# A change to a kernel

A Trainium2 kernel in raw Bass. Each change is traced through the code before it is run; then its result is given, and at the end why.

## The inputs

From the reference program:

~~~python
D_MODEL = 1024
BATCH = 1
SEQ = 512
DEPTH = 1
HEAD_DIM = 64
N_ATT_HEADS = 12
ATT_WIDTH = N_ATT_HEADS * HEAD_DIM
DILATED_PATTERNS = ((128, 1), (512, 4), (2048, 16))
ATT_BLOCK = 128
SSM_EXPAND = 2
SSM_INNER = SSM_EXPAND * D_MODEL
SSM_HEAD_DIM = 64
SSM_HEADS = SSM_INNER // SSM_HEAD_DIM
SSM_GROUPS = 8
SSM_STATE = 128
SSM_CONV = 4
SSM_CHUNK = 128
CONV_DIM = SSM_INNER + 2 * SSM_GROUPS * SSM_STATE
FFN_HIDDEN = 4 * D_MODEL
N_BRANCHES = 2
IN_SPLITS = (ATT_WIDTH, ATT_WIDTH, ATT_WIDTH, SSM_INNER, CONV_DIM, SSM_HEADS, N_BRANCHES * D_MODEL)
IN_PROJ_WIDTH = sum(IN_SPLITS)
RMS_EPS = 1e-6
D_MIX = D_MODEL
D_CONV = D_MIX // 2
D_RET = D_MIX - D_CONV
N_RET_HEADS = 4
RET_HEAD_DIM = D_RET // N_RET_HEADS
CONV_WIDTH = 31
CHUNK = 128
D_FF = ((8 * D_MODEL // 3 + 255) // 256) * 256
D_PLE = 256
ROPE_BASE = 10000.0
EPS = 1e-6
D_IN = 2 * D_CONV + 4 * D_RET
_drawn_inputs = setup_inputs
def setup_inputs(seed=0):
    out = dict(first_inputs(seed))
    for name, value in second_inputs(seed + 1).items():
        if name != "x":
            out[name + "_2"] = value
    return out
def setup_inputs(seed=0):
    import zlib
    import numpy as np
    out = dict(_drawn_inputs(seed))
    spreads = {}
    factors = {'b_gate': 8.0,
     'mix_pre_norm_2': 6.559,
     'conv_dw_b_2': 22.25,
     'conv_ln_w_2': 46.185,
     'conv_ln_b_2': 46.036,
     'mix_post_norm_2': 33.197,
     'ffn_pre_norm_2': 41.984,
     'ffn_post_norm_2': 174.815,
     'ple_post_norm_2': 200.0}
    for name, (base, spread) in spreads.items():
        noise = np.random.default_rng([zlib.crc32(name.encode()), seed]).standard_normal(out[name].shape)
        drawn = base * np.exp(spread * noise) if base else spread * noise
        out[name] = __import__('jax').numpy.asarray(drawn.astype(out[name].dtype))
    for name, factor in factors.items():
        out[name] = (out[name] * factor).astype(out[name].dtype)
    return out
~~~

## The kernel

This version passes the check below. Parts that the changes do not touch are left out, as marked.

~~~python
from collections import namedtuple
import numpy as np
import concourse.bass as bass
from concourse import mybir
F32 = mybir.dt.float32
F32R = mybir.dt.float32r
ALU = mybir.AluOpType
ACT = mybir.ActivationFunctionType
P = 128
T = 512
D = 1024
C8 = D // P
# ... lines 13 to 20 left out
HPG = S_HEADS // GROUPS
# ... lines 22 to 50 left out
MIX2_ORDER += [(part, h) for h in range(R_HEADS) for part in ("q2", "k2", "v2", "g2")]
# ... lines 52 to 59 left out
CONV_TAPS = [(0, t) for t in range(1, 11)]
CONV_TAPS += [tap for t in range(1, 21) for tap in ((0, t + 10), (1, t))]
CONV_TAPS += [(1, t) for t in range(21, 25)]
CONV_TAPS += [tap for t in range(1, 7) for tap in ((1, t + 24), (2, t))]
CONV_TAPS += [(2, t) for t in range(7, 13)]
CONV_TAPS += [tap for t in range(1, 19) for tap in ((2, t + 12), (3, t))]
CONV_TAPS += [(3, t) for t in range(19, CONV31)]
ROW = {("ret", 0): 0, ("ret", 1): 1, ("ret", 2): 2, "ln": 3, ("ret", 3): 4}
ROW_AT = {n: (8, 12, 48) if n == ROW["ln"] else (0, 4, 40) for n in ROW.values()}
R_BANK, R_OFF = (4, 5, 7, 5), (0, 0, 0, 3 * P)
LAST_TAP = [CONV_TAPS.index((c, CONV31 - 1)) for c in range(D_CONV // P)]
# ... lines 71 to 96 left out
for _name, _n in (("pre1", 8), ("post1", 8), ("fpre1", 8), ("fpost1", 8), ("gate_b", 16), ("ssm_norm", 16),
                  ("d_skip", 16), ("conv4", GROUPS * 4 * (CONV4 + 1)),
                  ("pre2", 8), ("post2", 8), ("fpre2", 8), ("fpost2", 8), ("ple", 8),
                  ("conv31", 4 * (CONV31 + 1)), ("ln_w", 4), ("ln_b", 4),
# ... lines 101 to 140 left out
def block_program(nc, weights, x, p, vectors, constants, att_tables, ret_tables, acs_dram, out):
    base = (nc.sbuf_base + 63) // 64 * 64
    top = [base]
    def place(name, shape, dt=F32, at=None):
        size = 4 * int(np.prod(shape[1:]))
        offset = top[0] if at is None else at
        if at is None:
            top[0] += (size + 31) // 32 * 32
        return nc.alloc_sbuf_tensor_at(name, shape, dt, offset=offset)
# ... lines 150 to 161 left out
    half = place("half", [P, 32])
# ... lines 163 to 165 left out
    tiny = place("tiny", [P, 64])
# ... lines 167 to 172 left out
    work = top[0] + (u_at - top[0]) % 2048
    K = 1024
    y = place("y", [P, 2 * GROUPS, T], at=work)
    y_lo = place("y_lo", [P, 2 * GROUPS, T], F32R, at=work)
    dist = place("dist", [P, 2 * T], at=work)
    bias = place("bias", [P, 2, T], at=work + 4 * K)
    att_hi = place("att_hi", [P, PAIRS, T], F32R, at=work + 8 * K)
    att_lo = place("att_lo", [P, PAIRS, T], F32R, at=work + 20 * K)
    x_hi = place("x_hi", [P, C8, T], F32R, at=work + 8 * K)
    x_lo = [place(f"x_lo{n}", [P, C8 // 2, T], F32R, at=work + (24, 64)[n] * K) for n in range(2)]
    x_factor = place("x_factor", [P, T], at=s_at)
    m_at = work + 32 * K
    att_acc = place("att_acc", [P, C8, T], at=m_at)
    mix_hi = place("mix_hi", [P, C8, T], F32R, at=m_at)
    logits = place("logits", [P, 4, T], at=m_at)
    p_t = place("p_t", [P, 4, QB, P], at=m_at + 8 * K)
    g_at = work + 48 * K
    post = place("post", [P, 8, T], at=g_at)
    hd = place("hd", [P, 8, P], at=g_at + 8 * K)
    acs_h = place("acs_h", [S_HEADS, T], at=g_at + 12 * K)
    zz = place("zz", [P, 4, T], at=g_at + 16 * K)
    y_hi = place("y_hi", [P, 2 * GROUPS, T], F32R, at=g_at)
    xd = place("xd", [P, QB, 2 * P], at=g_at + 24 * K)
    xw = place("xw", [P, QB, 2 * P], at=g_at + 28 * K)
    k_t = [place(f"k_t{n}", [P, T], at=g_at + (24 + 2 * n) * K) for n in range(2)]
    q_t = [place(f"q_t{n}", [P, T], at=g_at + (28 + 2 * n) * K) for n in range(2)]
    tail = g_at + 32 * K
    b_tok = place("b_tok", [P, QB, P], at=tail)
    v_tok = place("v_tok", [P, QB, P], at=tail)
    states = place("states", [P, 3, 2 * P], at=tail + 2 * K)
    v_t = place("v_t", [P, T], at=tail + 2 * K)
    gm = place("gm", [P, QB, P], at=tail + 5 * K)
    mix_lo = [place("mix_lo0", [P, C8 // 2, T], F32R, at=tail), place("mix_lo1", [P, C8 // 2, T], F32R, at=s_at)]
    bc = place("bc", [P, HPG, T], at=xs_at)
    decay = place("decay", [P, HPG, T], at=xs_at + 8 * K)
    th = place("th", [P, 2, T], at=s_at)
    y_g = place("y_g", [P, 2, T], at=s_at + 4 * K)
    v_at = work + 40 * K
    v_hi = place("v_hi", [P, C8, T], F32R, at=v_at)
    v_lo = place("v_lo", [P, C8, T], F32R, at=v_at + 16 * K)
    t_at = work + 72 * K
    tmp = place("tmp", [P, 2, T], at=t_at)
    p_raw = place("p_raw", [P, 2, T], at=t_at + 12 * K)
    wide = place("wide", [P, C8, T], at=v_at + 16 * K)
    ffn_acc = place("ffn_acc", [P, C8, T], at=work)
    glu = place("glu", [P, 8, T], at=v_at)
    cat31 = place("cat31", [P, 4, T + CONV31 - 1], at=work)
    cv = place("cv", [P, 4, T], at=work + 8704)
    rt = place("rt", [P, 6, T], at=work + 17 * K)
    r_at = work + 29 * K
    r_q = place("r_q", [P, T], at=r_at)
    r_k = place("r_k", [P, T], at=r_at + 2 * K)
# ... lines 225 to 230 stand in the diff
    r_vtok = place("r_vtok", [P, QB, P], at=t_at + 8 * K)
    r_s = place("r_s", [P, QB * (QB + 1) // 2 * P], at=t_at + 10 * K)
    r_o = place("r_o", [P, T], at=t_at + 15 * K)
    x_scale = place("x_scale", [P, T], at=t_at + 17 * K)
    S_OFF = [0, 512, 896, 1152]
    early = {}
    for _name, _first, _places in (("ffn", UNIT0["ffn"], (16, 24, 48)), ("mix2", UNIT0["mix2"], (30, 72, 80)),
                                   ("swiglu", UNIT0["swiglu"], (16, 24, 32))):
        for _j, _k in enumerate(_places):
            early[_first + _j] = (place(f"{_name}_hi{_j}", [P, TILES * P], F32R, at=work + _k * K)[:],
                                  place(f"{_name}_lo{_j}", [P, TILES * P], F32R, at=work + (_k + 4) * K)[:])
        for _u, _slot in ((_first + 3, _first % RING), (_first + 4, (_first + 3) % RING)):
            early[_u] = (w_hi[:, _slot, :], w_lo[:, _slot, :])
    def halves(u, slot):
        if isinstance(u, int) and u in early:
            return early[u]
        return w_hi[:, slot, :], w_lo[:, slot, :]
    h_hi = place("h_hi", [P, H2, T], F32R, at=work)
    h_lo = place("h_lo", [P, H2, T], F32R, at=work + 44 * K)
    gate = place("gate", [P, 3, T], at=work + 16 * K)
    gate_t = place("gate_t", [P, 3, T], at=work + 22 * K)
    h_tmp = place("h_tmp", [P, T], at=work + 88 * K)
    h_scale = place("h_scale", [P, T], at=cst_at + 4 * 3 * P)
    pj = place("pj", [P, C8, T], at=work)
    ple_tanh = place("ple_tanh", [P, 2, T], at=t_at)
    ps = [nc.alloc_psum_tensor(f"bank{i}", [P, T], F32) for i in range(8)]
    ms, rb = ps[2], ps[3]
    rb_half = (ps[3][:, 0:H], ps[6][:, H:T])
    rb_last = (ps[3][:, 0:H], ps[4][:, H:T])
    two_tail = [ps[b][:].rearrange("p (a n) -> p a n", a=2) for b in (4, 6)]
    one_tail = [ps[b][:, 0:H] for b in (5, 7)]
    sems = {}
    def sem(name):
        if name not in sems:
            sems[name] = nc.alloc_semaphore(name)
        return sems[name]
    landed = [sem(f"slot_landed{s}") for s in range(RING)]
    x_landed = [sem(f"x_landed{c}") for c in range(C8 // 2)]
    hi_done, lo_done, slot_inside = sem("hi_done"), sem("lo_done"), sem("slot_ended_inside_output")
    out_ready = [sem("out_ready0"), sem("out_ready1"), None, sem("out_ready3"), None, None, None, sem("out_ready7")]
    out_free = [sem("out_free0"), sem("out_free1"), None, sem("out_free3"), None, None, None, sem("out_free7")]
    sq_ready, sq_used = sem("sq_ready"), sem("sq_used")
    var_ready, sd_ready = sem("var_ready"), sem("sd_ready")
    factor_ready, rb_ready = sem("factor_ready"), sem("rb_ready")
    n_ready, u_hi_ready, u_ready = sem("n_ready"), sem("u_hi_ready"), sem("u_ready")
    x_ready = sem("x_ready")
    def v(name, k=0, n=1):
        return vec[:, VEC[name] + k:VEC[name] + k + n]
    def chunk(a, c):
        return a(c) if callable(a) else a[:, c, :]
# ... lines 281 to 298 left out
    with block:
# ... lines 300 to 334 left out
        def _(pool):
# ... lines 336 to 381 left out
            for u in range(mix0, glu1):
                low_halves(u)
                for h in range(R_HEADS):
# ... lines 385 to 390 left out
                    if h < R_HEADS - 2 and u == JOBS["g2", h + 1].unit + RING:
# ... lines 392 to 403 left out
        def _(pe):
# ... lines 405 to 767 left out
            def unit2(name, between={}, apart=0, bank=None):
                job = JOBS[name]
                pe.wait_ge(lo_done, job.unit + 1)
                pe.wait_ge(out_free[job.bank], job.m + 1 - apart)
                for t in range(TILES):
                    if t in between:
                        between[t]()
                    last = exact(ps[job.bank if bank is None else bank][:], job.unit % RING, t, u_hi[:, t, :], u_lo[:, t, :],
                                 t == 0, t == TILES - 1, job.unit)
                last.then_inc(out_ready[job.bank], 1)
# ... lines 778 to 804 left out
            def spread(bank, factor):
                pe.wait_ge(sem("row_factor"), factor + 1)
# ... lines 807 to 810 left out
            def ret_spread(h):
                spread(6, ROW["ret", h]).then_inc(sem("ret_rb"), 1)
            def conv_mean(c0, c1):
                for c in range(c0, c1):
                    pe.wait_ge(sem("conv_done"), max(c + 1, 3))
                    last = mm(ps[2][:], ones, cv[:, c, :], start=(c == 0), stop=(c == 3))
                if c1 == 4:
                    last.then_inc(sem("mean_sum"), 1)
            def conv_squares(c0, c1):
                pe.wait_ge(sem("centred"), 4)
                for c in range(c0, c1):
                    pe.wait_ge(sem("centred_squared"), c + 1)
                    for t in range(QB):
                        last = mm(ps[2][:, t:t + 1], ln_t[:, c, t * P:(t + 1) * P], ones[:, 0:1],
                                  start=(c == 0 and t == 0), stop=(c == 3), skip_group_check=True)
                if c1 == 4:
                    last.then_inc(sem("ln_summed"), 1)
            def out2_chunk(n):
                c = OUT2_CHUNKS[n]
                if c >= 4:
                    pe.wait_ge(sem("ret_split"), c - 3)
                else:
                    pe.wait_ge(sem("conv_split"), c + 1)
                for j in range(3):
                    job = JOBS["out2", j]
                    if n == 0:
                        pe.wait_ge(lo_done, job.unit + 1)
                        if job.bank < 2:
                            pe.wait_ge(out_free[job.bank], job.m + 1)
                        else:
                            pe.wait_ge(sem("conv_done"), 4)
                    last = exact(ps[job.bank][:], job.unit % RING, c, v_hi[:, c, :], v_lo[:, c, :], n == 0, n == C8 - 1)
                    if n == C8 - 1:
                        last.then_inc(out_ready[job.bank], 1)
            four_units(Turn("mix2"), 24, "fpost1")
            unit2(("a", 2), {2: lambda: wide_sum("pre2"), 6: lambda: stat_broadcast(STATS["pre2"][1])}, 2, SIXTH)
            unit2(("b", 2), {}, 2, FIFTH)
            unit2(("a", 3))
            unit2(("b", 3))
            last_head = R_HEADS - 1
            for h in range(R_HEADS):
                unit2(("q2", h), {2: lambda: ret_spread(h - 2)} if h > 1 else {})
                if h:
                    ret_scores(h - 1)
                    values_turn(h - 1)
                unit2(("k2", h))
                if h:
                    ret_values(h - 1)
                unit2(("v2", h))
                if h:
# ... lines 861 to 867 stand in the diff
            conv_squares(0, 2)
            out2_chunk(0)
            conv_squares(2, 4)
            ret_values(last_head)
# ... lines 872 to 881 stand in the diff
                if job.bank < 2:
                    pe.wait_ge(out_free[job.bank], job.m + 1)
                for t in range(TILES):
                    last = exact(ps[job.bank][:], job.unit % RING, t, v_hi[:, t, :], v_lo[:, t, :], t == 0, t == TILES - 1)
                last.then_inc(out_ready[job.bank], 1)
            halved_tail("post2", JOBS["out2", 0].unit, v_hi, v_lo)
            four_units(Turn("swiglu"), 40, "post2")
            apart_unit(Turn("swiglu", 1), 0, FIFTH, {2: lambda: wide_sum("fpre2"),
                                                     6: lambda: stat_broadcast(STATS["fpre2"][1])})
            apart_unit(Turn("swiglu", 1), 1, SIXTH)
            for j in range(2, 4):
                unit(Turn("swiglu", 1), j, j % 2, j // 2, u_hi, u_lo)
            with pe.Fori(2, H2 // 2) as i:
                turn = Turn("swiglu", i)
                for j in range(4):
                    unit(turn, j, j % 2, j // 2, u_hi, u_lo)
            q, k = STATS["fpost2"]
            for i in range(2):
                turn = Turn("down2", i)
                for n in range(4):
                    for s in range(3):
                        chunks = range(s * TILES, min(H2, (s + 1) * TILES))
                        unit(turn, 3 * n + s, n % 2, n // 2, h_hi, h_lo,
                             sem("hidden2_ready") if (i, n) == (0, 0) else None, 0,
                             [(t, c) for t, c in enumerate(chunks)], first=(s == 0), last=(s == 2))
            turn = Turn("ple_proj")
            pe.wait_ge(sem("p_split"), 1)
            for n in range(C8):
                if n == 1:
                    stat_sum(q + C8)
                elif n == 3:
                    stat_broadcast(k)
                bank = n % 2
                if n % 4 == 0:
                    pe.wait_ge(lo_done, turn.unit(n // 4) + 1)
                pe.wait_ge(out_free[bank], turn.out(bank, n // 2) + 1)
                for c in range(2):
                    last = exact(ps[bank][:], turn.slot(n // 4), n % 4 * 2 + c, s_hi[:, c, :], s_lo[:, c, :],
                                 c == 0, c == 1)
                last.then_inc(out_ready[bank], 1)
            keep_clock(3, bank=7, cols=3 * P)
            outputs("ple_gate", WHOLE, u_hi, u_lo, u_ready, 56)
            halved_tail("ple", Turn("ple_gate").unit(0), u_hi, u_lo)
            freed(pe, Turn("ple_gate", 1), 0, 0)
            keep_clock(2, bank=0, cols=3 * P)
            half_sum("ple", 1)
            keep_clock(2, bank=0, cols=3 * P)
            half_spread("ple", 1)
        @block.scalar
        def _(act):
# ... lines 932 to 962 left out
            def load_root_table():
                af(tiny[:, 62:63], tiny[:, 63:64], ACT.Sqrt)
# ... lines 965 to 1003 left out
            def raw_high(c):
                act.wait_ge(x_landed[c // 2], 16 if c >= 2 else 32)
                af(x_hi[:, c, :], xs[:, c, :], ACT.Identity, scale=pre1_w[:, c:c + 1]).then_inc(sem("x_hi_done"), 1)
# ... lines 1007 to 1014 left out
            load_root_table()
# ... lines 1016 to 1047 left out
            def q_in(i):
                evict(("q", i), q_t[i % 2][:], scale=-float(HEAD) ** -0.5)
# ... lines 1050 to 1055 left out
            def exponentials(step):
                n = (step % QB + 1) * P
                for h in range(2):
                    block, b = 2 * (step % 2) + h, (2 * step + h) % 8
                    act.wait_ge(sem("logits_done"), 2 * step + h + 1)
                    af(logits[:, block, 0:n], logits[:, block, 0:n], ACT.Exp, scale=-1.0,
                       bias=tiny[:, 8 + b:9 + b], accum_out=tiny[:, 16 + b:17 + b]).then_inc(sem("exp_done"), 1)
# ... lines 1063 to 1071 left out
            def first_tap(g, j):
# ... lines 1073 to 1081 left out
                af(post[:, 4 * (g % 2) + j, :], ps[job.bank][:], ACT.Identity, scale=vec[:, at + CONV4 - 1:at + CONV4],
                   bias=vec[:, at + CONV4:at + CONV4 + 1]).then_inc(sem("first_tap"), 1)
                refill(group_jobs(g)[j])
            def tanh_conv(g, j):
# ... lines 1086 to 1088 left out
                af(th[:, j % 2, :], post[:, 4 * (g % 2) + j, :], ACT.Tanh, scale=0.5).then_inc(sem("tanh_done"), 1)
            def z_tanh(g, j):
# ... lines 1091 to 1094 left out
                af(zz[:, 2 * (g % 2) + j, :], ps[job.bank][:], ACT.Tanh, scale=0.5).then_inc(sem("z_tanh"), 1)
# ... lines 1096 to 1102 left out
            def decays(g, a):
# ... lines 1104 to 1107 left out
                for h in heads:
                    for c in range(QB):
                        w = slice(c * P, (c + 1) * P)
                        last = af(decay[:, h, w], bc[:, h, w], ACT.Relu, scale=-1.0,
                                  bias=heads_t[:, 1, c, g * HPG + h:g * HPG + h + 1])
                    last.then_inc(sem("decay_gap"), 1)
                for h in heads:
                    act.wait_ge(sem("decay_gap"), g * 4 + h + 1)
                    af(decay[:, h, :], decay[:, h, :], ACT.Exp, scale=-1.0).then_inc(sem("decay_exp"), 1)
# ... lines 1117 to 1132 left out
            for step in range(QB * PAIRS):
# ... lines 1134 to 1155 left out
                if step == 2:
                    act.wait_ge(sem("dt_abs"), 1)
                    af(hd[:, 4, :], hd[:, 3, :], ACT.Exp, scale=-1.0).then_inc(sem("dt_exp"), 1)
# ... lines 1159 to 1227 left out
            def gate_a(c):
# ... lines 1229 to 1234 left out
                af(th[:, c % 2, :], ps[job.bank][:], ACT.Tanh, scale=0.5, bias=half[:, c:c + 1])\
                    .then_inc(out_free[job.bank], 1)
                refill(("ga", c))
            def gate_s(c):
# ... lines 1239 to 1242 left out
                af(sq[:, c % 2, :], ps[job.bank][:], ACT.Tanh, scale=0.5, bias=half[:, C8 + c:C8 + c + 1])\
# ... lines 1244 to 1285 left out
            load_root_table()
# ... lines 1287 to 1293 left out
            def high(name, first_x, h, c):
                act.wait_ge(x_ready, first_x + h * C8 + c + 1)
                af(u_hi[:, c, HALF[h]], xs[:, c, HALF[h]], ACT.Identity, scale=v(name, c)).then_inc(u_hi_ready, 1)
# ... lines 1297 to 1352 left out
            def glu_value(n):
                job = JOBS["a", n]
                act.wait_ge(out_ready[job.bank], job.m + 1)
                af(glu[:, 2 * n, :], ps[{1: THIRD, 2: SIXTH}.get(n, job.bank)][:], ACT.Copy, scale=0.5)\
# ... lines 1357 to 1384 left out
            load_root_table()
# ... lines 1386 to 1407 left out
            def glu_tanh(n):
                act.wait_ge(out_free[JOBS["b", n].bank], JOBS["b", n].m + 2)
                af(glu[:, 2 * n + 1, :], glu[:, 2 * n + 1, :], ACT.Tanh, scale=0.5).then_inc(sem("glu_tanh"), 1)
            def conv_seed(c):
# ... lines 1412 to 1414 left out
                af(ps[2 + c % 2][:], cat31[:, c, 0:T], ACT.Identity, scale=conv_weight(c, 0)).then_inc(sem("conv_seeded"), 1)
            def conv_out(c):
                act.wait_ge(sem("tap_done"), LAST_TAP[c] + 1)
                af(cv[:, c, :], ps[2 + c % 2][:], ACT.Identity, bias=conv_weight(c, CONV31)).then_inc(sem("conv_done"), 1)
# ... lines 1419 to 1432 left out
            def gate_tanh(h):
                job = JOBS["g2", h]
# ... lines 1435 to 1437 left out
                af(r_o[:], r_g[:, h % 2, :], ACT.Tanh, scale=0.5).then_inc(sem("r_g_tanh"), 1)
# ... lines 1439 to 1448 left out
            def row_root(n):
                act.wait_ge(sem("row_var"), n + 1)
                var, sd, _ = ROW_AT[n]
                af(tiny[:, sd:sd + QB], tiny[:, var:var + QB], ACT.Sqrt).then_inc(sem("row_sd"), 1)
            def ret_high(h):
                act.wait_ge(sem("ret_normed"), h + 1)
                af(v_hi[:, h + 4, :], r_o[:], ACT.Copy).then_inc(sem("ret_hi"), 1)
            glu_tanh(0)
            act.wait_ge(out_ready[JOBS["a", 2].bank], JOBS["a", 2].m + 1)
            refill(("b", 1))
            conv_seed(0)
            glu_value(2)
            refill(("a", 2))
            glu_tanh(1)
            conv_seed(1)
            refill(("b", 2))
            glu_value(3)
            refill(("a", 3))
            glu_tanh(2)
            refill(("b", 3))
            glu_tanh(3)
            for h in range(R_HEADS):
                head_in("q2", h, r_q)
                if h:
                    values_by_token(h - 1)
                head_in("k2", h, r_k)
                swapped(h)
                if h == 1:
                    conv_out(0)
                    conv_seed(2)
                if h:
                    ret_square(h - 1)
                if h == 3:
                    conv_out(2)
                head_in("v2", h, r_v)
                if h == 3:
                    load_root_table()
                if h:
                    row_root(ROW["ret", h - 1])
                if h < 3:
                    refill(("g2", h))
                if h:
                    ret_high(h - 1)
                if h == 1:
                    conv_out(1)
                    conv_seed(3)
                if h < 3:
                    gate_tanh(h)
            last_head = R_HEADS - 1
            conv_out(3)
            refill(("g2", last_head))
            for c in range(4):
                act.wait_ge(sem("centred"), c + 1)
                af(ln_t[:, c, :], cv[:, c, :], ACT.Square).then_inc(sem("centred_squared"), 1)
            values_by_token(last_head)
# ... lines 1504 to 1528 stand in the diff
                act.wait_ge(out_ready[job.bank], job.m + 1)
                if c < 4:
                    refill(("out2", c))
                square(q + c, c, ps[job.bank][:])
                af(y_u[:, c, :], ps[job.bank][:], ACT.Copy).then_inc(out_free[job.bank], 1)
                if c == 3:
                    for early_unit in range(3):
                        early_split("swiglu", early_unit)
            early_split("swiglu", 3)
            load_root_table()
            two_ready("post2", 0)
            square_two("post2", 0, two_tail[0])
            copy_two("post2", 0)
            one_ready("post2", 0)
            square_one("post2", 0, one_tail[0])
            copy_one("post2", 0)
            half_root("post2", 0)
            high_and_tail("post2", "fpre2", 32)
            second_high("post2", "fpre2", 32, "swiglu", beside=True)
            early_split("swiglu", 5)
            early_split("swiglu", 6)
            stat_root(STATS["fpre2"][1])
            af(tiny[:, 62:63], tiny[:, 63:64], ACT.Tanh)
            def gated_high(i):
                turn = Turn("swiglu", i)
                for n in range(2):
                    ahead(turn, 2 * n)
                    freed(act, turn, 0, n)
                    af(sq[:, 1, :], sq[:, 0, :], ACT.Tanh, scale=0.5).then_inc(sem("gate2_tanh"), 1)
                    ahead(turn, 2 * n + 1)
                    act.wait_ge(sem("hidden2_made"), i * 2 + n + 1)
                    af(h_hi[:, i * 2 + n, :], h_tmp[:], ACT.Copy).then_inc(sem("hidden2_hi"), 1)
            def opening_tanh(n):
                if n:
                    act.wait_ge(sem("opening_scaled"), n)
                else:
                    freed(act, Turn("swiglu", 0), 0, 0)
                af(gate_t[:, n, :], gate[:, n, :], ACT.Tanh, scale=0.5).then_inc(sem("gate2_tanh"), 1)
            def opening_high(n):
                act.wait_ge(sem("hidden2_made"), n + 1)
                af(h_hi[:, n, :], h_tmp[:], ACT.Copy).then_inc(sem("hidden2_hi"), 1)
            ended(act, Turn("swiglu", 1), 0)
            early_split("swiglu", 7)
            for n in range(3):
                opening_tanh(n)
            early_split("swiglu", 8)
            opening_high(0)
            ahead(Turn("swiglu", 1), 2)
            opening_high(1)
# ... lines 1578 to 1580 left out
            af(sq[:, 1, :], sq[:, 0, :], ACT.Tanh, scale=0.5).then_inc(sem("gate2_tanh"), 1)
# ... lines 1582 to 1613 left out
            for c in range(WHOLE):
# ... lines 1615 to 1619 left out
                af(ple_tanh[:, c % 2, :], ps[j % 2][:], ACT.Tanh, scale=0.5).then_inc(out_free[j % 2], 1)
# ... lines 1621 to 1625 left out
            def tanh_two(h):
                two_ready("ple", h)
                af(ple_tanh[:, 1, :].rearrange("p (a n) -> p a n", a=2), two_tail[h], ACT.Tanh, scale=0.5)\
                    .then_inc(sem("tail_tanh"), 1)
            def tanh_one(h):
                one_ready("ple", h)
                af(ple_tanh[:, 0, 0:H], one_tail[h], ACT.Tanh, scale=0.5).then_inc(sem("tail_tanh"), 1)
# ... lines 1633 to 1650 left out
        def _(dve):
            tt, ts, stt = nc.vector.tensor_tensor, nc.vector.tensor_scalar, nc.vector.scalar_tensor_tensor
# ... lines 1653 to 1663 left out
            def factors(width, eps, k, input_var=None):
                if input_var is None:
                    ts(tiny[:, 0:4], ms[:, 0:QB], 1.0 / width, eps, ALU.mult, ALU.add).then_inc(var_ready, 1)
                else:
                    ts(tiny[:, 0:4], ms[:, 0:QB], 1.0 / width, None, ALU.mult)
# ... lines 1669 to 1708 left out
            def factored(name, dst, scale=None):
# ... lines 1710 to 1713 left out
                if scale is None:
                    tt(dst, src, rows, ALU.mult).then_inc(out_free[job.bank], 1)
                else:
                    stt(out=dst, in0=src, scalar=scale, in1=rows, op0=ALU.mult, op1=ALU.mult)\
                        .then_inc(out_free[job.bank], 1)
            def half_var(name, h, eps, input_var):
                at, col = slice(2 * h, 2 * h + 2), slice(52 + 2 * h, 54 + 2 * h)
                dve.wait_ge(sq_used, STATS[name][0] + WHOLE + 2 * h + 2)
                if input_var is None:
                    ts(tiny[:, at], ms[:, at], 1.0 / D, eps, ALU.mult, ALU.add).then_inc(var_ready, 1)
                else:
                    ts(tiny[:, at], ms[:, at], 1.0 / D, None, ALU.mult)
# ... lines 1726 to 1747 left out
            def halved_norm(name, y, scale, n0, eps=EPS, input_var=None, evict=None):
# ... lines 1749 to 1783 left out
                def rest(i):
                    h, c = divmod(i, C8)
                    dve.wait_ge(u_hi_ready, n0 + i + 1)
                    stt(out=u_lo[:, c, HALF[h]], in0=xs[:, c, HALF[h]], scalar=v(scale, c),
# ... lines 1788 to 1807 left out
            nc.vector.memset(half[:], 0.0).then_inc(out_free[1], 1)
# ... lines 1809 to 1825 left out
            ts(half[:, 0:16], v("gate_b", 0, 16), 0.5, None, ALU.mult)
            ts(half[:, 16:32], v("d_skip", 0, 16), 0.5, None, ALU.mult)
# ... lines 1828 to 1835 left out
            def biases(i):
                for h in range(2):
                    stt(out=bias[:, h, :], in0=dist[:, 0:T], scalar=slopes[:, 2 * i + h:2 * i + h + 1],
                        in1=dist[:, T:2 * T], op0=ALU.mult, op1=ALU.add)
                dve.drain()
            def logit(step):
                n = (step % QB + 1) * P
                for h in range(2):
# ... lines 1844 to 1848 left out
                    nc.vector.tensor_tensor_reduce(
                        out=logits[:, block, 0:n], in0=ps[2 + block][:, 0:n], in1=bias[:, h, T - n:T],
                        scale=1.0, scalar=3e38, op0=ALU.add, op1=ALU.min,
                        accum_out=tiny[:, 8 + b:9 + b]).then_inc(sem("logits_done"), 1)
            def normal(step):
                n = (step % QB + 1) * P
                for h in range(2):
# ... lines 1856 to 1859 left out
                    ts(logits[:, block, 0:n], logits[:, block, 0:n], tiny[:, 44 + b:45 + b], None, ALU.mult)\
# ... lines 1861 to 1873 left out
            def dt_parts():
                dve.drain()
                ts(hd[:, 1, :], hd[:, 0, :], 0.0, None, ALU.min)
                ts(hd[:, 2, :], hd[:, 0, :], 0.0, None, ALU.max)
                dve.drain()
                tt(hd[:, 3, :], hd[:, 2, :], hd[:, 1, :], ALU.subtract).then_inc(sem("dt_abs"), 1)
            def dt_ratio():
                dve.wait_ge(sem("dt_exp"), 2)
                ts(hd[:, 1, :], hd[:, 4, :], 2.0, None, ALU.add)
# ... lines 1883 to 1889 left out
                ts(hd[:, 0, :], hd[:, 5, :], 1.0 / 17, None, ALU.mult)
# ... lines 1891 to 1894 left out
            def dt_done():
# ... lines 1896 to 1902 left out
                ts(heads_t[:, 0, :, :], heads(3), 0.125, None, ALU.mult)
# ... lines 1904 to 2045 left out
            def y_gate(g, j):
                dve.wait_ge(sem("y_done"), 2 * g + j + 1)
                skip = half[:, 16 + 2 * g + j:17 + 2 * g + j]
# ... lines 2049 to 2055 left out
            def y_factors(g):
# ... lines 2057 to 2060 left out
                ts(tiny[:, 0:4], tiny[:, 4:8], 1.0 / (2 * P), 4 * EPS, ALU.mult, ALU.add).then_inc(sem("ssm_var"), 1)
# ... lines 2062 to 2068 left out
                ts(tiny[:, 52:56], tiny[:, 52:56], -0.5, 1.5, ALU.mult, ALU.add)
# ... lines 2070 to 2192 left out
            ts(tiny[:, 56:60], ms[:, 0:QB], 1.0 / D, EPS, ALU.mult, ALU.add)
# ... lines 2194 to 2220 left out
            def tables_scaled():
# ... lines 2222 to 2224 left out
                ts(half[:, 0:4], v("ln_b", 0, 4), 0.5, None, ALU.mult)
# ... lines 2226 to 2237 left out
            def taps(first, end):
                for n in range(first, end):
                    c, t = CONV_TAPS[n]
                    if t == 1:
                        dve.wait_ge(sem("conv_seeded"), c + 1)
                    else:
                        dve.wait_ge(sem("tap_done"), CONV_TAPS.index((c, t - 1)) + 1)
                    at = VEC["conv31"] + c * (CONV31 + 1) + t
                    stt(out=ps[2 + c % 2][:], in0=cat31[:, c, t:t + T], scalar=vec[:, at:at + 1], in1=ps[2 + c % 2][:],
                        op0=ALU.mult, op1=ALU.add).then_inc(sem("tap_done"), 1)
# ... lines 2248 to 2254 left out
                dve.wait_ge(sem("sine_part"), 2 * R_HEADS)
                for j, dst in enumerate((rot_q, rot_k)):
                    dve.wait_ge(sem("cosine_part"), 2 * (R_HEADS - 1) + j + 1)
                    tt(dst[:], dst[:], rot_s[:, j, :], ALU.add).then_inc(sem("rotated"), 1)
            def decayed(h):
                for kb, made in ((0, 1), (1, 3), (3, 3), (2, 4)):
                    n = T - kb * P
                    dve.wait_ge(sem("r_scores"), h * 4 + made)
                    stt(out=r_s[:, S_OFF[kb]:S_OFF[kb] + n], in0=ps[R_BANK[kb]][:, R_OFF[kb]:R_OFF[kb] + n],
                        scalar=tiny[:, 56 + kb:57 + kb], in1=rt[:, h + 2, 0:n], op0=ALU.mult, op1=ALU.mult)\
                        .then_inc(sem("decayed"), 1)
            def ret_gate(h):
                job = JOBS["g2", h]
                dve.wait_ge(out_ready[job.bank], job.m + 1)
                tt(r_g[:, h % 2, :], ps[job.bank][:], x_scale[:], ALU.mult).then_inc(out_free[job.bank], 1)
            def ret_silu(h):
                dve.wait_ge(sem("r_g_tanh"), h + 1)
                stt(out=r_g[:, h % 2, :], in0=r_o[:], scalar=1.0, in1=r_g[:, h % 2, :], op0=ALU.add, op1=ALU.mult)
            def row(n, k):
                at = ROW_AT[n][k]
                return tiny[:, at:at + QB]
            def row_var(n, sums, width):
                ts(row(n, 0), sums, 1.0 / width, EPS, ALU.mult, ALU.add).then_inc(sem("row_var"), 1)
            def row_factor(n):
                dve.wait_ge(sem("row_sd"), n + 1)
                nc.vector.reciprocal(row(n, 2), row(n, 1))
                dve.drain()
                stt(out=tiny[:, 52:56], in0=row(n, 2), scalar=-0.5, in1=row(n, 2), op0=ALU.mult, op1=ALU.mult)
                dve.drain()
                tt(tiny[:, 52:56], tiny[:, 52:56], row(n, 0), ALU.mult)
                dve.drain()
                stt(out=row(n, 2), in0=tiny[:, 52:56], scalar=1.5, in1=row(n, 2), op0=ALU.add, op1=ALU.mult)\
                    .then_inc(sem("row_factor"), 1)
            def ret_var(h):
                dve.wait_ge(sem("ret_summed"), h + 1)
                row_var(ROW["ret", h], ps[6][:, 0:QB], P)
            def ret_norm(h):
                dve.wait_ge(sem("ret_rb"), h + 1)
                stt(out=r_g[:, h % 2, :], in0=r_g[:, h % 2, :], scalar=0.5, in1=ps[6][:], op0=ALU.mult, op1=ALU.mult)
                dve.drain()
                tt(r_o[:], r_g[:, h % 2, :], ps[7][:], ALU.mult).then_inc(sem("ret_normed"), 1)
            def ret_rest(h):
                dve.wait_ge(sem("ret_hi"), h + 1)
                tt(v_lo[:, h + 4, :], r_o[:], v_hi[:, h + 4, :].bitcast(F32), ALU.subtract).then_inc(sem("ret_split"), 1)
            def centre(c):
                dve.wait_ge(sem("mean_sum"), 1)
                stt(out=cv[:, c, :], in0=ps[2][:], scalar=-1.0 / D_CONV, in1=cv[:, c, :], op0=ALU.mult, op1=ALU.add)\
                    .then_inc(sem("centred"), 1)
            def ln_scale(c):
# ... lines 2304 to 2312 stand in the diff
                tt(v_lo[:, c, :], cv[:, c, :], v_hi[:, c, :].bitcast(F32), ALU.subtract).then_inc(sem("conv_split"), 1)
            glu_scale(0)
            glu_product(0)
            taps(0, 2)
            glu_scale(1)
            taps(2, 4)
            glu_product(1)
            taps(4, 6)
            glu_scale(2)
            taps(6, 14)
            tables_scaled()
            glu_scale(3)
            taps(14, 16)
            glu_product(2)
            taps(16, 18)
            glu_product(3)
            taps(18, 32)
            rotate(0)
            taps(32, 36)
            ret_gate(0)
            taps(36, 44)
            ret_silu(0)
            decayed(0)
            done = 63
            taps(44, done)
            for h in range(2):
                ret_var(h)
                rotate(h + 1)
                row_factor(ROW["ret", h])
                taps(done, done + 1)
                ret_gate(h + 1)
                ret_norm(h)
                taps(done + 1, done + 7)
                decayed(h + 1)
                ret_silu(h + 1)
                taps(done + 7, done + 27 if h == 0 else 115)
                done += 27
# ... lines 2350 to 2358 stand in the diff
                centre(c)
            ret_gate(3)
            decayed(3)
            ret_silu(3)
            dve.wait_ge(sem("ln_summed"), 1)
# ... lines 2364 to 2384 stand in the diff
                dve.wait_ge(sem("gate2_tanh"), k + 1)
                stt(out=sq[:, 1, :], in0=sq[:, 1, :], scalar=1.0, in1=sq[:, 0, :], op0=ALU.add, op1=ALU.mult)
                dve.drain()
            def hidden(k):
                dve.drain()
                stt(out=h_tmp[:], in0=sq[:, 1, :], scalar=0.5, in1=h_scale[:], op0=ALU.mult, op1=ALU.mult)\
                    .then_inc(sem("hidden2_made"), 1)
                dve.wait_ge(sem("hidden2_hi"), k + 1)
                tt(h_lo[:, k, :], h_tmp[:], h_hi[:, k, :].bitcast(F32), ALU.subtract)\
                    .then_inc(sem("hidden2_ready"), 1)
                dve.drain()
            def opening_scaled(k):
                ready(Turn("swiglu", k // 2), 0, k % 2)
                scaled = tt(gate[:, k, :], ps[(0, THIRD, FIFTH)[k]][:], h_scale[:], ALU.mult)
                if k == 0:
                    scaled.then_inc(out_free[0], 3)
                else:
                    scaled.then_inc(sem("opening_scaled"), 1)
            def opening_gated(k):
                dve.wait_ge(sem("gate2_tanh"), k + 1)
                stt(out=sq[:, 1, :], in0=gate_t[:, k, :], scalar=1.0, in1=gate[:, k, :], op0=ALU.add, op1=ALU.mult)
                dve.drain()
                ready(Turn("swiglu", k // 2), 1, k % 2)
                product = tt(sq[:, 1, :], sq[:, 1, :], ps[(1, FOURTH, SIXTH)[k]][:], ALU.mult)
                if k == 0:
                    product.then_inc(out_free[1], 3)
                hidden(k)
            def gated(i, n):
                turn = Turn("swiglu", i)
                ready(turn, 0, n)
                tt(sq[:, 0, :], ps[0][:], h_scale[:], ALU.mult).then_inc(out_free[0], 1)
                silu_gate(i * 2 + n)
                ready(turn, 1, n)
                tt(sq[:, 1, :], sq[:, 1, :], ps[1][:], ALU.mult).then_inc(out_free[1], 1)
                hidden(i * 2 + n)
            for k in range(3):
                opening_scaled(k)
            for k in range(3):
                opening_gated(k)
            gated(1, 1)
            with dve.Fori(2, H2 // 2) as i:
                gated(i, 0)
                gated(i, 1)
            for c in range(C8):
                sum_squares(STATS["fpost2"][0], c)
            for bank in range(2):
                dve.wait_ge(out_free[bank], OUT0["ple_proj"][bank] + 1)
            stat("fpost2")
            def out_scaled(c):
                if c < C8:
# ... lines 2435 to 2494 left out
def weight_stream(w):
# ... lines 2496 to 2539 left out
    for part, i in MIX2_ORDER:
# ... lines 2541 to 2544 left out
        else:
            columns(w_in2, 2 * D_CONV + ("q2", "k2", "v2", "g2").index(part) * 512 + i * P)
# ... lines 2547 to 2559 left out
def feature_vectors(w):
    vec = np.zeros((P, NVEC), np.float32)
    def put(name, a, at=0):
        a = a.reshape(-1, P).T
        vec[:, VEC[name] + at:VEC[name] + at + a.shape[1]] = a
    for name, key in (("pre1", "norm_mix_pre_w"), ("post1", "norm_mix_post_w"), ("fpre1", "norm_ffn_pre_w"),
# ... lines 2566 to 2568 left out
                      ("ln_w", "conv_ln_w_2"), ("ln_b", "conv_ln_b_2")):
        put(name, w[key][0])
    put("d_skip", np.repeat(w["d_skip"][0], HEAD))
    taps = np.concatenate([w["conv_w"][0], w["conv_b"]])
    for g in range(GROUPS):
        for j, c in enumerate((2 * g, 2 * g + 1, 16 + g, 24 + g)):
            vec[:, VEC["conv4"] + (4 * g + j) * 5:VEC["conv4"] + (4 * g + j + 1) * 5] = taps[:, c * P:(c + 1) * P].T
    taps = np.concatenate([w["conv_dw_w_2"][0], w["conv_dw_b_2"]])
    for c in range(4):
        vec[:, VEC["conv31"] + c * 32:VEC["conv31"] + (c + 1) * 32] = taps[:, c * P:(c + 1) * P].T
# ... lines 2579 to 2581 left out
def shape_constants():
# ... lines 2583 to 2600 left out
    ret = np.zeros((P, 6, T), np.float32)
    ret[:, 0] = np.cos(ang)
    ret[:, 1] = np.sin(ang) * np.where(i < 64, -1.0, 1.0)[:, None]
    rel = np.arange(T)[None, :] - i[:, None]
    for h in range(R_HEADS):
        log_g = np.log(np.float32(1.0 - 2.0 ** (-5.0 - h)))
        ret[:, 2 + h] = np.where(rel >= 0, np.exp(np.float64(log_g) * np.maximum(rel, 0)), 0.0) * 128.0 ** -0.5
    return cst, tables, ret
# ... lines 2609 to 2628 left out
~~~

## The check

Each version is built for the chip and then run in the instruction-level simulator with its race detector on. The run must end, and the outputs must be finite and agree with the reference within bounds. A version can fail by a data race, a semaphore race, a deadlock, NaN or inf, wrong values, a read of memory that it has not written, or a refusal by the build. The simulator fills memory that was never written with NaN and refuses most reads of bytes that still belong to an earlier tile.

## Change 1, to the kernel above

~~~diff
--- before.py
+++ after.py
@@ -225,6 +225,7 @@
     r_v = place("r_v", [P, T], at=r_at + 4 * K)
     r_g = place("r_g", [P, 2, T], at=r_at + 6 * K)
     ln_t = place("ln_t", [P, 4, T], at=work)
+    ln_b = place("ln_b", [P, 4, T], at=work + 17 * K)
     rot_q = place("rot_q", [P, T], at=t_at)
     rot_k = place("rot_k", [P, T], at=t_at + 2 * K)
     rot_s = place("rot_s", [P, 2, T], at=t_at + 4 * K)
@@ -861,7 +862,7 @@
                     ret_sum(h - 1)
                 if h < last_head:
                     unit2(("g2", h))
-            unit2(("g2", last_head), {3: lambda: ret_spread(last_head - 1), 5: lambda: conv_mean(0, 3)})
+            unit2(("g2", last_head), {6: lambda: ret_spread(last_head - 1), 7: lambda: conv_mean(0, 3)})
             conv_mean(3, 4)
             ret_scores(last_head)
             values_turn(last_head)
@@ -872,10 +873,11 @@
             spread(2, ROW["ln"]).then_inc(sem("ln_rb"), 1)
             ret_sum(last_head)
             out2_chunk(1)
-            out2_chunk(2)
-            ret_spread(last_head)
-            for n in range(3, C8):
+            for n in range(2, C8 - 1):
                 out2_chunk(n)
+                if n == 5:
+                    ret_spread(last_head)
+            out2_chunk(C8 - 1)
             for c in range(3, WHOLE):
                 job = JOBS["out2", c]
                 pe.wait_ge(lo_done, job.unit + 1)
@@ -1504,25 +1506,25 @@
             gate_tanh(last_head)
             load_root_table()
             row_root(ROW["ln"])
+            af(tiny[:, 60:61], tiny[:, 63:64], ACT.Tanh)
             ret_square(last_head)
-            row_root(ROW["ret", last_head])
             def ln_tanh(c):
                 act.wait_ge(sem("ln_scaled"), c + 1)
                 af(ln_t[:, c, :], cv[:, c, :], ACT.Tanh, scale=0.5, bias=half[:, c:c + 1]).then_inc(sem("ln_tanh"), 1)
-                act.wait_ge(sem("ln_tanh"), c + 1)
-                af(cv[:, c, :], cv[:, c, :], ACT.Identity, scale=0.5, bias=half[:, c:c + 1]).then_inc(sem("ln_biased"), 1)
             def conv_high(c):
                 act.wait_ge(sem("conv_silu"), c + 1)
                 af(v_hi[:, c, :], cv[:, c, :], ACT.Copy).then_inc(sem("conv_hi"), 1)
             ln_tanh(0)
             ln_tanh(1)
             conv_high(0)
-            ret_high(last_head)
             ln_tanh(2)
             conv_high(1)
             ln_tanh(3)
+            load_root_table()
             conv_high(2)
+            row_root(ROW["ret", last_head])
             conv_high(3)
+            ret_high(last_head)
             q, _ = STATS["post2"]
             for c in range(WHOLE):
                 job = JOBS["out2", c]
@@ -2304,9 +2306,12 @@
                 dve.wait_ge(sem("ln_rb"), 1)
                 stt(out=cv[:, c, :], in0=cv[:, c, :], scalar=v("ln_w", c), in1=ps[2][:], op0=ALU.mult, op1=ALU.mult)\
                     .then_inc(sem("ln_scaled"), 1)
+            def ln_bias(c):
+                dve.drain()
+                ts(ln_b[:, c, :], cv[:, c, :], 0.5, half[:, c:c + 1], ALU.mult, ALU.add)
             def conv_silu(c):
-                dve.wait_ge(sem("ln_biased"), c + 1)
-                stt(out=cv[:, c, :], in0=ln_t[:, c, :], scalar=1.0, in1=cv[:, c, :], op0=ALU.add, op1=ALU.mult)\
+                dve.wait_ge(sem("ln_tanh"), c + 1)
+                stt(out=cv[:, c, :], in0=ln_t[:, c, :], scalar=1.0, in1=ln_b[:, c, :], op0=ALU.add, op1=ALU.mult)\
                     .then_inc(sem("conv_silu"), 1)
             def conv_rest(c):
                 dve.wait_ge(sem("conv_hi"), c + 1)
@@ -2350,9 +2355,8 @@
             ret_var(2)
             taps(115, 117)
             row_factor(ROW["ret", 2])
-            taps(117, 119)
+            taps(117, len(CONV_TAPS))
             ret_norm(2)
-            taps(119, len(CONV_TAPS))
             rotate(3)
             rotated_last()
             for c in range(4):
@@ -2364,21 +2368,25 @@
             row_var(ROW["ln"], ps[2][:, 0:QB], D_CONV)
             row_factor(ROW["ln"])
             ln_scale(0)
+            ln_bias(0)
             ln_scale(1)
+            conv_silu(0)
+            ln_bias(1)
             ret_var(3)
             ln_scale(2)
-            ln_scale(3)
-            row_factor(ROW["ret", 3])
-            conv_silu(0)
-            ret_norm(3)
             conv_rest(0)
             conv_silu(1)
+            ln_bias(2)
+            ln_scale(3)
             conv_rest(1)
+            conv_silu(2)
+            ln_bias(3)
+            conv_rest(2)
+            row_factor(ROW["ret", 3])
+            conv_silu(3)
+            ret_norm(3)
+            conv_rest(3)
             ret_rest(3)
-            conv_silu(2)
-            conv_rest(2)
-            conv_silu(3)
-            conv_rest(3)
             halved_norm("post2", y_u, "fpre2", 40)
             keep_scale("fpre2", h_scale)
             def silu_gate(k):
~~~

### Trace

1. The hunks in order.
- `ln_b`, [P,4,T], 8 KiB at `work + 17K`.
- PE, last g2 unit: `ret_spread(2)` moves from t=3 to t=6, `conv_mean(0, 3)` from t=5 to t=7.
- PE: `ret_spread(last_head)` now follows `out2_chunk(5)`.
- ACT: a Tanh into `tiny[:, 60:61]`, a root-table load, `row_root` and `ret_high` of head 3 moved later, the Identity on `cv` and `ln_biased` removed.
- DVE: new `ln_bias`. `conv_silu` now waits on `ln_tanh` and reads `ln_b`.
- DVE: all taps now precede `ret_norm(2)`.
- DVE: the tail is reordered.

2. Placement of `ln_b`. It covers 17K to 25K. `cv` starts at 8704 and ends at 16896, below 17408. `ln_t` ends at 8K, and `r_q` starts at 29K. The overlap is with `rt`, 2 KiB per row: rows 0 to 3. Rows 0 and 1 (cosine, sine) serve the rotation of head 3. `rotated_last` waits for `sine_part` 8 and `cosine_part` 7 and 8 on DVE before any `ln_bias`. Rows 2 and 3 serve `decayed(0)` and `decayed(1)`, both earlier on DVE. `decayed(3)` reads row 5, at 27K to 29K, outside. The `ln_summed` wait also follows it.

3. Who next takes those bytes? The swiglu early halves at 16K and 24K. ACT splits units 0 to 2 only after c == 3 of the output loop, past `conv_high(3)`, whose wait for `conv_silu` 4 covers every read of `ln_b`.

4. The moved taps. After `taps(117, len(CONV_TAPS))` DVE does `ret_norm(2)`, waiting for `ret_rb` 3. PE reaches `ret_spread(2)` at t=6, needing `row_factor` 3, which DVE has issued before the final taps. `conv_mean(0, 3)` needs `conv_done` 3. ACT runs `conv_out(2)` before `head_in("v2", 3)`, and no later value feeds it. ACT's `ret_high(2)` needs `ret_normed` 3 and precedes `conv_out(3)`. PE has sent `ret_rb` 3 before `conv_mean(3, 4)` asks for `conv_done` 4. No cycle appears.

5. ACT/DVE exchange in the tail. ACT: root ln, square 3, tanh 0, tanh 1, high 0, tanh 2, high 1, tanh 3, table, high 2, root ret3, high 3, ret_high 3. DVE: scale 0, bias 0, scale 1, silu 0 (tanh 1), bias 1, ret_var 3, scale 2, rest 0 (hi 1), silu 1 (tanh 2), bias 2, scale 3, rest 1 (hi 2), silu 2 (tanh 3), bias 3, rest 2 (hi 3), row_factor (row_sd 5), silu 3 (tanh 4), ret_norm, rest 3, ret_rest. ACT's tanh 2 needs `ln_scaled` 3, after `ret_var(3)`. That needs PE's `ret_sum(3)`, fed by the square already done. ACT's root ret3 needs `row_var` 5, already made. High 3 needs silu 4, after `row_sd` 5, which precedes it. These two queues make progress.

6. Does PE's later spread close a cycle? `ret_norm(3)` waits for `ret_rb` 4, and both `conv_rest(3)` and `ret_rest(3)` stand behind it. So chunks 3 and 7 must lie at positions 6 and 7 of `OUT2_CHUNKS`. Its definition is not printed. Chunk 2 at position 5 needs `conv_split` 3 from `conv_rest(2)`, before the row factor. The printed lines neither show the cycle nor exclude it.

7. Tables and scratch. `row_root(ROW["ln"])` comes before the Tanh load, and `load_root_table()` before the last root. Column 60 lies outside the printed 56 to 59 and 62, 63. The rows of ret3 are tiny 0, 4, 40, those of ln are 8, 12, 48. The shared 52:56 is rewritten only after a drain. Bank 6 is re-spread after `row_factor` 5, which follows DVE's read in `ret_var(3)`.

8. `ln_bias` input. `ln_scale(0)` writes `cv[:,0]`, then `dve.drain()`, then the `ts`. That read-after-write is closed. `half[:, 0:4]` was written far earlier. Operands are FP32 SBUF with a [P,1] scalar, which is legal.

9. `ln_b` output: what orders `ts(ln_b[:, c, :], ...)` before `stt(... in1=ln_b[:, c, :] ...)`? The `ts` has no increment. For c=0 the DVE queue is: drain, bias 0, scale 1, wait `ln_tanh` 1, silu 0. `ln_tanh` 1 comes from ACT after `ln_scaled` 1, incremented by scale 0, before bias 0. The wait therefore says nothing about bias 0. The next drain is at the head of `ln_bias(1)`, after silu 0.

10. c=1: bias 1, ret_var 3, scale 2, rest 0, silu 1. Rest 0 waits for `conv_hi` 1, which descends from silu 0, before bias 1. `ret_summed` 4 descends from ACT's square. `ln_tanh` 2 descends from scale 1, again before bias 1. There is no drain between. c=2: bias 2, scale 3, rest 1 (`conv_hi` 2, from silu 1), silu 2 (`ln_tanh` 3, from scale 2). Nothing again. c=3: `row_factor(ROW["ret", 3])` has drains between bias 3 and silu 3, so that one is closed.

11. Does queue order suffice? The Trainium skill's VectorE page says its pipeline flush does not make a same-engine read-after-write safe, and that a semaphore is what the vendor's compiler asks for. It also reports that one intervening DVE op removed the stale read on silicon. Each of c=0 to 2 has such an op, so the values would probably come out right. That is a measurement, though, not an ordering edge. The kernel itself keeps explicit edges in comparable places: `taps` waits for its own `tap_done` on t-1 even when a tap of another channel stands between, and `hidden` drains between its steps.

12. A companion access: `ln_bias(c)` reads `cv[:, c]`, and `conv_silu(c)` overwrites it on the same queue. The removed ACT code waited on its own `ln_tanh` between reading `cv` and overwriting it. The new pair has no such wait for c=0 to 2. The `ln_tanh` wait covers only ACT's read of `cv`.

13. Weighing. Deadlock would need an unfavourable `OUT2_CHUNKS`, which cannot be read. The `ln_b` write and read for c=0, 1, 2 lack both drain and semaphore on every schedule, so a detector that wants explicit same-engine ordering would report the access at `conv_silu(0)`. A pass remains possible if the detector accepts an intervening instruction as ordering. The forecast is a data race on `ln_b`.

Verdict before the run: it fails with a data race (chance of passing: 40 in 100).

### Result

The version failed with a data race.

~~~text
RaceCondition: Single-core race (core 0)
READ(ln_b_117) without proper synchronization with prior op WRITE(ln_b_117) which is DVE instruction #1297, but this READ is only synchronized with DVE instructions through #1296.
Prior Instruction I-13841 : DVE TensorScalarPtr out=[dt.float32@ln_b_117_set:[[2048, 128], [1, 512]]] in=[dt.float32@cv_110_set:[[2048, 128], [1, 512]], 0.5, dt.float32@half_58_set:[[32, 128], [1, 1]]] op0=AluOpType.mult reverse0=False op1=AluOpType.add reverse1=False apply_transpose=False is_tensor_scalar_addr=False is_scalar_tensor_tensor=False is_tensor_tensor_scan=False negate_second_output=False 
Current Instruction I-13845 : DVE TensorScalarPtr wait:S[ln_tanh]>=1 out=[dt.float32@cv_110_set:[[2048, 128], [1, 512]]] in=[dt.float32@ln_t_116_set:[[2048, 128], [1, 512]], 1, dt.float32@ln_b_117_set:[[2048, 128], [1, 512]]] op0=AluOpType.add reverse0=False op1=AluOpType.mult reverse1=False apply_transpose=False is_tensor_scalar_addr=False is_scalar_tensor_tensor=True is_tensor_tensor_scan=False negate_second_output=False  update:S[conv_silu]++1
~~~

## Why change 1 failed

Another version passed the same check. Against the failing version:

~~~diff
--- before.py
+++ after.py
@@ -2311,6 +2311,7 @@
                 ts(ln_b[:, c, :], cv[:, c, :], 0.5, half[:, c:c + 1], ALU.mult, ALU.add)
             def conv_silu(c):
                 dve.wait_ge(sem("ln_tanh"), c + 1)
+                dve.drain()
                 stt(out=cv[:, c, :], in0=ln_t[:, c, :], scalar=1.0, in1=ln_b[:, c, :], op0=ALU.add, op1=ALU.mult)\
                     .then_inc(sem("conv_silu"), 1)
             def conv_rest(c):
~~~

The rule comes from the message: a DVE read of bytes that an earlier DVE instruction wrote needs a drain or a semaphore that covers that write; queue order is not enough.

`ln_bias(0)` drains, then `ts(ln_b[:, c, :], cv[:, c, :], ...)` writes `ln_b` with no increment (I-13841, DVE #1297). `ln_scale(1)` follows, then `conv_silu(0)` reads `ln_b` (I-13845). Its only wait is `ln_tanh` 1. That count descends from ACT's tanh 0, which waits for `ln_scaled` 1 from `ln_scale(0)`, issued before #1297. The read is therefore covered only through #1296. The kernel before the change had ACT write the biased value and DVE wait on `ln_biased`, an edge that covered it.

The added `dve.drain()` between `dve.wait_ge(sem("ln_tanh"), c + 1)` and the `stt` makes the DVE finish its earlier writes first. It is a real ordering edge, not a silencer, and covers every c.

On a chip harm is unlikely (not run). The Trainium skill's VectorE page says a same-engine read-after-write is unsafe without protection, yet measures that one intervening DVE op removes the stale read. Each unprotected pair has at least one. That is a measurement, not a guarantee, and the checker does not accept it.

The trace in hindsight. The forecast was right, by the real cause. Step 9 decided it: the `ts` has no increment, and `ln_tanh` 1 descends from `ln_scale(0)`, before bias 0. The message names that pair.

Step 11 is false in "`hidden` drains between its steps": `hidden` drains at its start and end, and between its two instructions stands `dve.wait_ge(sem("hidden2_hi"), k + 1)`.

The companion overwrite of `cv` in step 12 was open in the failing version; the passing version's drain closes it too. Step 6 rested on the left-out `OUT2_CHUNKS`; the pass with the same order shows no cycle in the simulator. Whether the checker takes an intervening instruction as ordering, left open in step 13, is settled: it does not.

To carry over. When a value that ACT produced under a semaphore moves onto the DVE that consumes it, trace the consumer's remaining wait back to the last DVE instruction it proves complete. If that lies before the new write, a drain or a semaphore wait that covers that write is still needed.
